# A change to a kernel

A Trainium2 kernel in Tile for eight cores. Each change is traced through the code before it is run; then its result is given, and at the end why.

## The inputs

From the reference program:

~~~python
D_MODEL = 1024
BATCH = 1
SEQ = 512
DEPTH = 2
N_MIXERS = 2
EPS = 1e-6
BLOCK = 128
RET_HEADS = D_MODEL // 256
RET_DK = 256
RET_DV = 2 * RET_DK
RET_QK = RET_HEADS * RET_DK
RET_V = RET_HEADS * RET_DV
RET_IN = 2 * RET_QK + 2 * RET_V
ROPE_BASE = 10000.0
SB_HEADS = D_MODEL // 64
SB_DH = 64
SB_IN = 3 * SB_HEADS * SB_DH
D_FF = 2816
CONV_W = 3
kernel_name = "hybrid_retention_stickbreaking_convffn"
_drawn_inputs = setup_float32
def setup_float32(seed: int = 0) -> dict:
    key = jax.random.key(0)
    ks = jax.random.split(key, 16)
    n_ret = (DEPTH + 1) // 2
    n_sb = DEPTH // 2
    nrm = lambda k, shape, fan_in: jax.random.normal(k, shape, jnp.float32) * fan_in ** -0.5
    gain = lambda k, shape: 1.0 + 0.02 * jax.random.normal(k, shape, jnp.float32)
    return {
        "x": jax.random.normal(ks[0], (BATCH, SEQ, D_MODEL), jnp.float32),
        "ret_norm": gain(ks[1], (n_ret, D_MODEL)),
        "ret_w_in": nrm(ks[2], (n_ret, D_MODEL, RET_IN), D_MODEL),
        "ret_w_out": nrm(ks[3], (n_ret, RET_V, D_MODEL), RET_V),
        "sb_norm": gain(ks[4], (n_sb, D_MODEL)),
        "sb_w_in": nrm(ks[5], (n_sb, D_MODEL, SB_IN), D_MODEL),
        "sb_w_out": nrm(ks[6], (n_sb, SB_HEADS * SB_DH, D_MODEL), SB_HEADS * SB_DH),
        "ffn_norm": gain(ks[7], (DEPTH, D_MODEL)),
        "ffn_w_up": nrm(ks[8], (DEPTH, D_MODEL, 2 * D_FF), D_MODEL),
        "ffn_conv_w": nrm(ks[9], (DEPTH, CONV_W, 2 * D_FF), CONV_W),
        "ffn_conv_b": 0.02 * jax.random.normal(ks[10], (DEPTH, 2 * D_FF), jnp.float32),
        "ffn_w_down": nrm(ks[11], (DEPTH, D_FF, D_MODEL), D_FF),
        "final_norm": gain(ks[12], (D_MODEL,)),
    }
def setup_float32(seed=0):
    import zlib
    import numpy as np
    out = dict(_drawn_inputs(seed))
    spreads = {}
    factors = {'sb_norm': 5.093, 'ffn_norm': 3.006, 'ffn_conv_b': 3.062, 'final_norm': 2.89}
    for name, (base, spread) in spreads.items():
        noise = np.random.default_rng([zlib.crc32(name.encode()), seed]).standard_normal(out[name].shape)
        drawn = base * np.exp(spread * noise) if base else spread * noise
        out[name] = __import__('jax').numpy.asarray(drawn.astype(out[name].dtype))
    for name, factor in factors.items():
        out[name] = (out[name] * factor).astype(out[name].dtype)
    return out
def setup_inputs():
    return {k: jnp.asarray(v).astype(jnp.bfloat16) for k, v in setup_float32(0).items()}
~~~

## The kernel

This version passes the check below.

~~~python
import ml_dtypes
import numpy as np
import concourse.bass as bass
from concourse import mybir
A = mybir.ActivationFunctionType
O = mybir.AluOpType
AX = mybir.AxisListType
F32 = mybir.dt.float32
B16 = mybir.dt.bfloat16
RANKS = ("core_a", "core_b", "hbm")
EPS = 1e-6
T = 256
E = 2
FT = (128, 128, 96)
def input_shard_spec():
    return {
        "x": (None, None, RANKS),
        "ret_norm": (None, RANKS),
        "sb_norm": (None, RANKS),
        "ffn_norm": (None, RANKS),
        "final_norm": (RANKS,),
        "ret_w_out": (None, RANKS, None),
        "sb_w_out": (None, RANKS, None),
        "ffn_w_down": (None, RANKS, None),
    }
def _tables():
    i = np.arange(128)
    ident = (i[:, None] == i[None, :]).astype(np.float32)
    after = -(i[:, None] > i[None, :]).astype(np.float32)
    mask = np.where(i[:, None] >= i[None, :], -1e30, 0.0).astype(np.float32)
    mats = np.concatenate([ident, after, -np.ones((128, 128)), mask, np.ones((128, 128))], 1)
    pos = np.arange(512, dtype=np.float64)
    freq = 10000.0 ** (-np.arange(0, 256, 2, dtype=np.float64) / 256)
    ang = freq[:, None] * pos[None, :]
    j = np.arange(512)
    dec = []
    for h in range(4):
        lg = np.log(1.0 - 2.0 ** (-5.0 - h))
        d = j[None, :] - i[:, None]
        dec.append(np.where(d >= 0, np.exp(np.maximum(d, 0) * lg) / 16.0, 0.0))
    b = lambda a: np.ascontiguousarray(a).astype(ml_dtypes.bfloat16)
    trig = np.concatenate([np.cos(ang), np.sin(ang)], 1)
    return b(mats), trig.astype(np.float32), np.stack(dec).astype(np.float32)
def kernel(tc, ins, outs):
    nc = tc.nc
    V, S, P, G = nc.vector, nc.scalar, nc.tensor, nc.gpsimd
    mats_d, trig_d, dec_d = _tables()
    mats_d = nc.inline_tensor(mats_d, "k_mats")
    trig_d = nc.inline_tensor(trig_d, "k_trig")
    dec_d = nc.inline_tensor(dec_d, "k_dec")
    with (
        tc.sbuf_pool(name="keep", bufs=1) as keep,
        tc.sbuf_pool(name="work", bufs=2) as work,
        tc.psum_pool(name="pmm", bufs=6) as pmm,
        tc.psum_pool(name="psm", bufs=2) as psm,
    ):
        def kt(shape, dt, name):
            return keep.tile(shape, dt, name=name)
        share = {"ab": "p1", "ex": "p2", "ll": "gf", "ob": "av"}
        def wt(shape, dt, name):
            return work.tile(shape, dt, name=name, tag=share.get(name, name))
        def bank(name="mm"):
            return pmm.tile([128, 2, T], F32, name=name, tag="mm")
        def small(shape, name, dt=F32):
            return psm.tile(shape, dt, name=name, tag="sm")
        xin = kt([128, 4, 128], B16, "xin")
        mats = kt([128, 5, 128], B16, "mats")
        xsrc = ins["x"][0].rearrange("(b p) f -> p b f", p=128)
        nc.sync.dma_start(out=xin[:, 0:2], in_=xsrc[:, 0:2])
        nc.scalar.preload_act_table_set("silu_and_others")
        nc.scalar.dma_start(out=mats[:], in_=mats_d[:, :].rearrange("p (m c) -> p m c", m=5))
        nc.sync.dma_start(out=xin[:, 2:4], in_=xsrc[:, 2:4])
        IDN, AFT, NEG, MSK, ONE = (mats[:, i, :] for i in range(5))
        gains = kt([128, 5], B16, "gains")
        gainf = kt([128, 5], F32, "gainf")
        def load_gain(c, after=None):
            g = (ins["ret_norm"][0], ins["ffn_norm"][0], ins["sb_norm"][0], ins["ffn_norm"][1], ins["final_norm"][:])[c]
            d = nc.scalar.dma_start(out=gains[:, c : c + 1], in_=g.rearrange("(p o) -> p o", o=1))
            if after is not None:
                sync_after(d, after)
            G.tensor_copy(gainf[:, c : c + 1], gains[:, c : c + 1])
        load_gain(0)
        pid = nc.sync.partition_id()
        head = nc.sync.snap(pid // 2)
        wr = kt([128, 8, 4, 256], B16, "wr")
        rw = ins["ret_w_in"][0].rearrange("(k p) c -> p k c", p=128)
        def sync_after(load, *others):
            for o in others:
                if o is not None:
                    tc.add_manual_dep(
                        load.ins, o.ins.name,
                        mybir.DependencyInfo(mybir.DependencyClass.Sync, mybir.DependencyReason.DATA),
                        reason="keep the DMA queues clear for the exchanges",
                    )
        def load_wr(j, after=None):
            off = (head * 256, 1024 + head * 256, 2048 + pid * 256, 4096 + pid * 256)[j]
            sync_after(nc.sync.dma_start(out=wr[:, :, j, :], in_=rw[:, :, bass.ds(off, 256)]), after)
        trig = kt([128, 2, 512], F32, "trig")
        dec = kt([128, 512], F32, "dec")
        wro = kt([128, 2, 1024], B16, "wro")
        crow = kt([16, 352], B16, "crow")
        conv = kt([128, 3, 16], F32, "conv")
        wup = [kt([128, 8, 2, 352], B16, f"wup{l}") for l in range(2)]
        wdn = [kt([128, 3, 1024], B16, f"wdn{l}") for l in range(2)]
        wsb = kt([128, 8, 3, 128], B16, "wsb")
        wso = kt([128, 1024], B16, "wso")
        def load(after, out, in_):
            d = nc.sync.dma_start(out=out, in_=in_)
            sync_after(d, after)
        def load_k(after):
            load_wr(1, after)
            load(after, trig[:], trig_d[:, :].rearrange("p (m c) -> p m c", m=2))
            load_wr(2, after)
            load_wr(3, after)
        def load_ret(after):
            for c in range(1, 5):
                load_gain(c, after)
            load(after, dec[:], dec_d[bass.ds(head, 1), :, :].rearrange("o p c -> p (o c)"))
            load(after, wro[:], ins["ret_w_out"][0].rearrange("(k p) c -> p k c", p=128))
            for l in range(2):
                for gv in range(2):
                    r = (l * 2 + gv) * 4
                    off = gv * 2816 + pid * 352
                    load(after, crow[r : r + 3, :], ins["ffn_conv_w"][l][:, bass.ds(off, 352)])
                    load(after, crow[r + 3 : r + 4, :], ins["ffn_conv_b"][l : l + 1, bass.ds(off, 352)])
        def load_up(l, kk, after):
            src = ins["ffn_w_up"][l].rearrange("(k p) c -> p k c", p=128)
            for gv in range(2):
                load(after, wup[l][:, kk, gv, :], src[:, kk, bass.ds(gv * 2816 + pid * 352, 352)])
        def load_down(l, after):
            src = ins["ffn_w_down"][l]
            load(after, wdn[l][:, 0:2, :], src[0:256, :].rearrange("(k p) c -> p k c", p=128))
            load(after, wdn[l][0:96, 2, :], src[256:352, :])
        def load_stick(j, after):
            if j < 3:
                src = ins["sb_w_in"][0].rearrange("(k p) c -> p k c", p=128)
                load(after, wsb[:, :, j, :], src[:, :, bass.ds(j * 1024 + pid * 128, 128)])
            else:
                load(after, wso[:], ins["sb_w_out"][0])
        half = kt([128, 2], F32, "nhalf")
        V.memset(half[:], -0.5)
        N_X = 18
        hs = [kt([128, T + E], B16, f"hs{h}") for h in range(2)]
        hr = [kt([128, 8, T + E], B16, f"hr{h}") for h in range(2)]
        as4 = [kt([128, 8, T + E], B16, f"as{h}") for h in range(2)]
        ar4 = [kt([128, 8, T + E], B16, f"ar{h}") for h in range(2)]
        shared = [t[:] for t in hr + ar4]
        xres = kt([128, 512], F32, "xres")
        qT = kt([128, 2, 512], B16, "qT")
        kT = kt([128, 2, 512], B16, "kT")
        vv = kt([128, 4, 256], B16, "vv")
        sqk = kt([128, 2, 2], F32, "sqk")
        steps = kt([128, 2, 2], F32, "steps")
        usb = [kt([128, 6, T + 2], F32, f"usb{h}") for h in range(2)]
        V.memset(usb[0][:, :, 0:2], 0.0)
        qS = kt([128, 2, 512], B16, "qS")
        G.memset(qS[:], 0.0)
        kS = kt([128, 512], B16, "kS")
        vS = kt([128, 4, 128], B16, "vS")
        with tc.collective(replica_groups=[list(range(8))], shared_outs=shared, sems=N_X) as cc:
            sems = list(cc.sems)
            todo = []
            def then_load(last):
                if todo:
                    for f, *a in todo.pop(0):
                        f(*a, last)
            def gather(dst, src):
                sem = sems.pop()
                inc = cc.remote_dma_broadcast_einops(dst, src, remote_sem=sem, repeat="R p f -> S p R f")
                cc.wait_inc(sem, inc, acquire=[dst])
            def alltoall(dst, src):
                sem = sems.pop()
                inc = cc.remote_dma_broadcast_einops(dst, src, remote_sem=sem, rearrange="R p S f -> S p R f")
                cc.wait_inc(sem, inc, acquire=[dst])
            def norm_scale(s, h):
                x = xres[:, h * T : (h + 1) * T]
                sq = wt([128, T], B16, "sq")
                V.tensor_mul(sq[:], x, x)
                S.activation(hs[h][:, 0:T], x, A.Copy, scale=gainf[:, s : s + 1])
                return sq
            def norm_send(h, sq):
                ps = small([128, 2], "ss")
                for b in range(2):
                    P.matmul(ps[:, b : b + 1], sq[:, b * 128 : (b + 1) * 128], ONE[:, 0:1], start=True, stop=True)
                last = V.tensor_copy(hs[h][:, T : T + 2], ps[:])
                gather(hr[h][:], hs[h][:])
                then_load(last)
            def meansq(h):
                st = wt([128, 2], F32, "st")
                V.tensor_reduce(st[:], hr[h][:, :, T : T + 2].rearrange("p r j -> p j r"), AX.X, O.add)
                V.tensor_scalar(st[:], st[:], 1.0 / 1024, EPS, O.mult, O.add)
                return st
            def rsqrt_of(h):
                st = meansq(h)
                rs = wt([128, 2], F32, "rs")
                G.tensor_tensor(rs[:], st[:], half[:], O.pow)
                return rs
            def spread(rs):
                hl = wt([128, 2, 2], B16, "rhl")
                V.tensor_copy(hl[:, 0, :], rs[:])
                V.tensor_sub(hl[:, 1, :], rs[:], hl[:, 0, :])
                ps = small([128, T], "rsp")
                for b in range(2):
                    for i in range(2):
                        P.matmul(ps[:, b * 128 : (b + 1) * 128], hl[:, i, b : b + 1].to_broadcast([128, 128]), IDN, start=i == 0, stop=i == 1)
                out = wt([128, T], F32, "rsb")
                S.copy(out[:], ps[:])
                return out
            def proj(ps, w, src, n=128):
                for k in range(8):
                    P.matmul(ps, w(k), src[:, k, 0:T], start=k == 0, stop=k == 7)
            def add_reduced(ps, h):
                x = xres[:, h * T : (h + 1) * T]
                V.tensor_add(x, ps, x)
            def retention(h):
                src = hr[h]
                t0 = h * T
                def rope(ps, dst):
                    p1 = wt([128, 2, T], F32, "p1")
                    p2 = wt([128, 2, T], F32, "p2")
                    V.tensor_mul(p1[:], ps[:], trig[:, :, t0 : t0 + T])
                    for m in range(2):
                        V.tensor_mul(p2[:, m, :], ps[:, m, :], trig[:, 1 - m, t0 : t0 + T])
                    V.tensor_sub(dst[:, 0, t0 : t0 + T], p1[:, 0, :], p1[:, 1, :])
                    V.tensor_add(dst[:, 1, t0 : t0 + T], p2[:, 0, :], p2[:, 1, :])
                bq = bank()
                for m in range(2):
                    proj(bq[:, m, :], lambda k: wr[:, k, 0, m * 128 : (m + 1) * 128], src)
                st = meansq(h)
                rs = wt([128, 2], F32, "rs")
                G.tensor_tensor(rs[:], st[:], half[:], O.pow)
                yield "q"
                rope(bq, qT)
                yield "rq"
                bk = bank()
                for m in range(2):
                    proj(bk[:, m, :], lambda k: wr[:, k, 1, m * 128 : (m + 1) * 128], src)
                V.tensor_scalar(steps[:, h, :], st[:], EPS, None, O.mult)
                V.tensor_mul(sqk[:, h, :], rs[:], rs[:])
                yield "k"
                rope(bk, kT)
                yield "rk"
                bv = bank()
                for b in range(2):
                    for k in range(8):
                        P.matmul(bv[:, b, :], src[:, k, b * 128 : (b + 1) * 128], wr[:, k, 2, :], start=k == 0, stop=k == 7)
                S.copy(vv[:, 2 * h : 2 * h + 2, :], bv[:])
                rsb = spread(rs)
                yield "v"
                bg = bank()
                for m in range(2):
                    proj(bg[:, m, :], lambda k: wr[:, k, 3, m * 128 : (m + 1) * 128], src)
                yield "g"
                gs = wt([128, 2, T], F32, "gs")
                gf = wt([128, 2, T], F32, "gf")
                V.tensor_mul(gf[:], bg[:], rsb[:].unsqueeze(1).to_broadcast([128, 2, T]))
                S.activation(gs[:], gf[:], A.Silu)
                yield "gf"
                nb = 2 * h + 2
                sc = wt([128, 4, T], B16, "sc")
                for sb in range(nb):
                    lo = max(sb * 128 - t0, 0)
                    ps = bank("scp")
                    for m in range(2):
                        P.matmul(ps[:, 0, lo:T], kT[:, m, sb * 128 : (sb + 1) * 128], qT[:, m, t0 + lo : t0 + T], start=m == 0, stop=m == 1)
                    off = t0 + lo - sb * 128
                    V.scalar_tensor_tensor(sc[:, sb, lo:T], ps[:, 0, lo:T], sqk[:, sb // 2, sb % 2 : sb % 2 + 1], dec[:, off : off + T - lo], O.mult, O.mult)
                yield "s"
                bo = bank()
                for m in range(2):
                    for sb in range(nb):
                        lo = max(sb * 128 - t0, 0)
                        P.matmul(bo[:, m, lo:T], vv[:, sb, m * 128 : (m + 1) * 128], sc[:, sb, lo:T], start=sb == 0, stop=sb == nb - 1)
                y = wt([128, 2, T], B16, "y")
                V.tensor_mul(y[:], bo[:], gs[:])
                osq = wt([128, 2, T], B16, "osq")
                S.activation(osq[:], bo[:], A.Square)
                yield "o"
                dst = as4[h]
                for b in range(2):
                    for n in range(2):
                        ps = bank()
                        pf = ps[:].rearrange("p a c -> p (a c)")
                        for m in range(2):
                            P.matmul(pf, y[:, m, b * 128 : (b + 1) * 128], wro[:, m, n * 512 : (n + 1) * 512], start=m == 0, stop=m == 1)
                        o = dst[:, n * 4 : n * 4 + 4, b * 128 : (b + 1) * 128]
                        last = (S.copy if n or h == 0 else V.tensor_copy)(o, pf.rearrange("p (d c) -> p d c", d=4))
                    if b == 0:
                        pss = small([128, 2], "oss")
                        for c in range(2):
                            for m in range(2):
                                P.matmul(pss[:, c : c + 1], osq[:, m, c * 128 : (c + 1) * 128], ONE[:, 0:1], start=m == 0, stop=m == 1)
                        V.tensor_copy(dst[:, :, T : T + 2], pss[:].unsqueeze(1).to_broadcast([128, 8, 2]))
                alltoall(ar4[h][:], dst[:])
                then_load(last)
                yield "end"
            def ret_reduce(h):
                rv = ar4[h]
                st = wt([128, 4, 2], F32, "st4")
                V.tensor_add(st[:], rv[:, 0:8:2, T : T + 2], rv[:, 1:8:2, T : T + 2])
                V.scalar_tensor_tensor(st[:], st[:], 1.0 / 512, steps[:, h : h + 1, :].to_broadcast([128, 4, 2]), O.mult, O.add)
                rs = wt([128, 4, 2], F32, "rs4")
                for b in range(2):
                    G.tensor_tensor(rs[:, :, b], st[:, :, b], half[:, 0:1].to_broadcast([128, 4]), O.pow)
                yield "p"
                dg = wt([128, 2, 4, 128], B16, "dg4")
                for b in range(2):
                    for hd in range(4):
                        V.tensor_scalar(dg[:, b, hd, :], IDN, rs[:, hd, b : b + 1], None, O.mult)
                yield "d"
                ps = bank()
                for b in range(2):
                    for r in range(8):
                        P.matmul(ps[:, 0, b * 128 : (b + 1) * 128], rv[:, r, b * 128 : (b + 1) * 128], dg[:, b, r // 2, :], start=r == 0, stop=r == 7)
                add_reduced(ps[:, 0, :], h)
                sq = norm_scale(1, h)
                yield "r"
                norm_send(h, sq)
                yield "end"
            def reduce(s, h):
                ps = bank()
                for r in range(8):
                    P.matmul(ps[:, 0, :], IDN, ar4[h][:, r, 0:T], start=r == 0, stop=r == 7)
                add_reduced(ps[:, 0, :], h)
                sq = norm_scale(s, h)
                yield "r"
                norm_send(h, sq)
                yield "end"
            def taps(m, n, l, gv, j):
                c = (l * 2 + gv) * 4 + j
                return conv[0:n, m, c : c + 1]
            def ffn(l, h):
                src = hr[h]
                u = usb[h]
                rsb = None
                ys = wt([128, 3, T], B16, "ys")
                held = []
                def mul():
                    if held:
                        m, n, sg, c = held.pop()
                        (G if m < 2 else V).tensor_mul(ys[0:n, m, :], sg[0:n], c[0:n])
                for m, n in enumerate(FT):
                    ps = bank()
                    for gv in range(2):
                        proj(ps[0:n, gv, :], lambda k: wup[l][:, k, gv, m * 128 : m * 128 + n], src)
                        if m == 2 and gv == 0:
                            yield "h"
                    yield "m"
                    if rsb is None:
                        rsb = spread(rsqrt_of(h))
                        yield "n"
                    j = slice(2 * m, 2 * m + 2)
                    cs = []
                    for gv in range(2):
                        i = 2 * m + gv
                        V.tensor_mul(u[0:n, i, 2 : 2 + T], ps[0:n, gv, :], rsb[0:n])
                        c0 = wt([128, T], F32, f"c0{gv}")
                        S.activation(c0[0:n], u[0:n, i, 2 : 2 + T], A.Identity, bias=taps(m, n, l, gv, 3), scale=taps(m, n, l, gv, 2))
                        cs.append(c0)
                    mul()
                    if m < 2:
                        t = wt([128, T], F32, "ct")
                        S.activation(t[0:n], u[0:n, 2 * m + 1, 0:T], A.Copy, scale=taps(m, n, l, 1, 0))
                    for d in (1, 2):
                        for gv in range(2):
                            if d == 2 and gv and m < 2:
                                G.tensor_add(cs[1][0:n], cs[1][0:n], t[0:n])
                                continue
                            V.scalar_tensor_tensor(
                                cs[gv][0:n], u[0:n, 2 * m + gv, 2 - d : 2 - d + T], taps(m, n, l, gv, 2 - d), cs[gv][0:n], O.mult, O.add
                            )
                    sg = wt([128, T], F32, "sg")
                    S.activation(sg[0:n], cs[0][0:n], A.Silu)
                    if h == 0:
                        G.tensor_copy(usb[1][0:n, j, 0:2], u[0:n, j, T : T + 2])
                    held.append((m, n, sg, cs[1]))
                    if m < 2:
                        mul()
                    yield "c"
                dst = as4[h]
                pss = [bank() for i in range(4)]
                def down(m, i):
                    n = FT[m]
                    for j in range(2):
                        d = 2 * i + j
                        P.matmul(pss[i][:, j, :], wdn[l][0:n, m, d * 128 : (d + 1) * 128], ys[0:n, m, :], start=m == 0 and j == 0, stop=m == 2 and j == 1)
                for i in range(4):
                    down(0, i)
                mul()
                for i in range(4):
                    down(1, i)
                yield "d"
                mul()
                for i in range(4):
                    down(2, i)
                    last = (V.tensor_copy if i % 2 else S.copy)(dst[:, 2 * i : 2 * i + 2, 0:T], pss[i][:])
                alltoall(ar4[h][:, :, 0:T], dst[:, :, 0:T])
                then_load(last)
                yield "end"
            def stick(h):
                src = hr[h]
                t0 = h * T
                nb = 2 * h + 2
                bqk = bank()
                for j in range(2):
                    proj(bqk[:, j, :], lambda k: wsb[:, k, j, :], src)
                rs = rsqrt_of(h)
                rsb = spread(rs)
                for hd in range(2):
                    hp = slice(hd * 64, hd * 64 + 64)
                    V.scalar_tensor_tensor(qS[hp, hd, t0 : t0 + T], bqk[hp, 0, :], 0.125, rsb[hp], O.mult, O.mult)
                V.tensor_mul(kS[:, t0 : t0 + T], bqk[:, 1, :], rsb[:])
                yield "qk"
                bv = bank()
                for b in range(2):
                    for k in range(8):
                        P.matmul(bv[:, 0, b * 128 : (b + 1) * 128], src[:, k, b * 128 : (b + 1) * 128], wsb[:, k, 2, :], start=k == 0, stop=k == 7)
                for b in range(2):
                    S.activation(vS[:, 2 * h + b, :], bv[:, 0, b * 128 : (b + 1) * 128], A.Copy, scale=rs[:, b : b + 1])
                yield "v"
                los = [max(sb * 128 - t0, 0) for sb in range(nb)]
                sp = wt([128, 4, 2, T], B16, "sp")
                ls = wt([128, 4, 2, T], B16, "ls")
                av = wt([128, 4, 2, T], B16, "av")
                zs = {}
                for sb in reversed(range(nb)):
                    ps = zs[sb] = bank("z")
                    lo = los[sb]
                    diag = sb * 128 >= t0
                    P.matmul(ps[:, :, lo:T], kS[:, sb * 128 : (sb + 1) * 128], qS[:, :, t0 + lo : t0 + T], start=True, stop=not diag)
                    if diag:
                        P.matmul(ps[:, :, lo : lo + 128], IDN, MSK.unsqueeze(1).to_broadcast([128, 2, 128]), start=False, stop=True)
                yield "z"
                lls = {}
                def chain(sb):
                    lo = los[sb]
                    z = zs[sb][:, :, lo:T]
                    ab = wt([128, 2, T], F32, "ab")[:, :, lo:T]
                    ex = wt([128, 2, T], F32, "ex")[:, :, lo:T]
                    ll = lls[sb] = wt([128, 2, T], F32, "ll")[:, :, lo:T]
                    S.activation(ab, z, A.Abs)
                    S.activation(ex, ab, A.Exp, scale=-1.0)
                    S.activation(ll, ex, A.Ln, bias=1.0)
                def soft(sb):
                    lo = los[sb]
                    z = zs[sb][:, :, lo:T]
                    V.scalar_tensor_tensor(sp[:, sb, :, lo:T], z, 0.0, lls[sb], O.max, O.add)
                    V.scalar_tensor_tensor(ls[:, sb, :, lo:T], z, 0.0, lls[sb], O.min, O.subtract)
                def logs(sb):
                    lo = los[sb]
                    ps = bank("la")
                    mm = [(IDN, ls, sb), (AFT, sp, sb)] + [(NEG, sp, j) for j in reversed(range(sb + 1, nb))]
                    for i, (w, r, j) in enumerate(mm):
                        P.matmul(ps[:, :, los[j] : T], w, r[:, j, :, los[j] : T], start=i == 0, stop=i == len(mm) - 1)
                    S.activation(av[:, sb, :, lo:T], ps[:, :, lo:T], A.Exp)
                for sb in reversed(range(nb)):
                    chain(sb)
                    yield "c"
                    soft(sb)
                    yield "f"
                    if sb < nb - 1:
                        logs(sb + 1)
                        yield "l"
                logs(0)
                yield "l"
                oT = wt([128, T], B16, "oT")
                po = psm.tile([64, 2, T], F32, name="po", tag="sm")
                for hd in range(2):
                    for sb in range(nb):
                        lo = los[sb]
                        P.matmul(po[:, hd, lo:T], vS[:, sb, hd * 64 : hd * 64 + 64], av[:, sb, hd, lo:T], start=sb == 0, stop=sb == nb - 1)
                    (S.copy if hd else V.tensor_copy)(oT[hd * 64 : hd * 64 + 64, :], po[:, hd, :])
                yield "o"
                dst = as4[h]
                for i in range(4):
                    ps = bank()
                    for j in range(2):
                        d = 2 * i + j
                        P.matmul(ps[:, j, :], wso[:, d * 128 : (d + 1) * 128], oT[:], start=True, stop=True)
                    last = (S.copy if i % 2 else V.tensor_copy)(dst[:, 2 * i : 2 * i + 2, 0:T], ps[:])
                alltoall(ar4[h][:, :, 0:T], dst[:, :, 0:T])
                then_load(last)
                yield "end"
            def final(h):
                rd = bank()
                for r in range(8):
                    P.matmul(rd[:, 0, :], IDN, ar4[h][:, r, 0:T], start=r == 0, stop=r == 7)
                add_reduced(rd[:, 0, :], h)
                x = xres[:, h * T : (h + 1) * T]
                xg = wt([128, T], B16, "xg")
                S.activation(xg[:], x, A.Copy, scale=gainf[:, 4:5])
                sq = wt([128, T], B16, "sq")
                V.tensor_mul(sq[:], x, x)
                yield "r"
                ps = small([128, 2, 128], "xo", B16)
                for b in range(2):
                    P.transpose(ps[:, b, :], xg[:, b * 128 : (b + 1) * 128], IDN)
                S.copy(hs[h][:, 0:256], ps[:].rearrange("p b f -> p (b f)"))
                norm_send(h, sq)
                yield "t"
                rs = rsqrt_of(h)
                ob = wt([128, 2, 8, 128], B16, "ob")
                for b in range(2):
                    if b:
                        V.tensor_scalar(ob[:, b], hr[h][:, :, b * 128 : (b + 1) * 128], rs[:, b : b + 1], None, O.mult)
                    else:
                        S.activation(ob[:, b], hr[h][:, :, b * 128 : (b + 1) * 128], A.Copy, scale=rs[:, b : b + 1])
                    (nc.sync if b else nc.scalar).dma_start(
                        out=outs[0][0, h * T + b * 128 : h * T + (b + 1) * 128, :],
                        in_=ob[:, b].rearrange("p r f -> p (r f)"),
                    )
                yield "end"
            cold = bank("cold")
            def warm(n):
                for i in range(n):
                    P.matmul(cold[:, 0, :], IDN, mats[:, 0:2, :].rearrange("p a c -> p (a c)"), start=True, stop=True)
            streams = {}
            def go(script):
                for step in script.split():
                    name, to = step.split(".")
                    at = next(streams[name])
                    assert at == to, (step, at)
            todo += [
                [(load_k,)],
                [(load_ret,), (load_up, 0, slice(0, 8))],
                [(load_down, 0)],
                [(load_stick, 0)],
                [(load_stick, 1)],
                [(load_stick, 2)],
                [(load_stick, 3)],
                [(load_up, 1, slice(0, 4))],
                [(load_up, 1, slice(4, 8))],
                [(load_down, 1)],
            ]
            load_wr(0)
            warm(4)
            for h in range(2):
                ps = small([128, T], "xt", B16)
                for b in range(2):
                    P.transpose(ps[:, b * 128 : (b + 1) * 128], xin[:, 2 * h + b, :], IDN)
                V.tensor_copy(xres[:, h * T : (h + 1) * T], ps[:])
                sq = norm_scale(0, h)
                warm(4)
                norm_send(h, sq)
            warm(8)
            order = tc.manual_schedule(engines={mybir.EngineType.PE, mybir.EngineType.Activation, mybir.EngineType.DVE})
            with order:
                streams.update(
                    ra=retention(0), rb=retention(1), x1=ret_reduce(0), y1=ret_reduce(1),
                    fa=ffn(0, 0), fb=ffn(0, 1), x2=reduce(2, 0), y2=reduce(2, 1),
                    sa=stick(0), sb=stick(1), x3=reduce(3, 0), y3=reduce(3, 1),
                    ga=ffn(1, 0), gb=ffn(1, 1), x4=final(0), y4=final(1),
                )
                go("ra.q ra.rq ra.k ra.rk ra.v ra.g ra.gf")
                pc = small([128, 3, 16], "pc", B16)
                for m, n in enumerate(FT):
                    P.transpose(pc[0:n, m, :], crow[:, m * 128 : m * 128 + n], IDN[0:16, 0:16])
                V.tensor_copy(conv[:, 0:2, :], pc[:, 0:2, :])
                V.tensor_copy(conv[0:96, 2, :], pc[0:96, 2, :])
                go("ra.s rb.q ra.o rb.rq rb.k ra.end rb.rk rb.v rb.g x1.p rb.gf x1.d rb.s x1.r rb.o x1.end rb.end")
                go("fa.m fa.n y1.p fa.c y1.d fa.m fa.c fa.h y1.r fa.m y1.end fa.c fa.d")
                go("fb.m fb.n fa.end fb.c fb.m fb.c fb.h x2.r fb.m x2.end fb.c")
                nc.scalar.preload_act_table_set("natural_log_exp_and_others")
                go("fb.d sa.qk fb.end")
                go("sa.v sa.z sa.c sa.f sa.c y2.r y2.end sa.f sa.l sa.l sb.qk sb.v sa.o sb.z sb.c sa.end")
                go("sb.f sb.c sb.f sb.l sb.c sb.f sb.l sb.c x3.r x3.end sb.f sb.l sb.l")
                nc.scalar.preload_act_table_set("silu_and_others")
                go("sb.o sb.end ga.m ga.n ga.c ga.m ga.c ga.h y3.r ga.m y3.end ga.c ga.d")
                go("gb.m gb.n ga.end gb.c gb.m gb.c gb.h x4.r gb.m x4.t gb.c gb.d gb.end x4.end y4.r y4.t y4.end")
~~~

## The check

Each version is built for the chip and then run in the instruction-level simulator with its race detector on. The run must end, and the outputs must be finite and agree with the reference within bounds. A version can fail by a data race, a semaphore race, a deadlock, NaN or inf, wrong values, a read of memory that it has not written, or a refusal by the build. The simulator fills memory that was never written with NaN and refuses most reads of bytes that still belong to an earlier tile. Tile gives a tile its slot at its first write; tiles of one tag take their slots in the order in which the code first writes them, while other ready work may be reordered; a deadlock over slots is found when the kernel is built. The race detector takes semaphore waits and drains, with what follows from them, as order. Queue order serves between TensorE's matmuls and transposes, except in the row-tile case below; on another engine it does not order a compute instruction's write after an earlier compute instruction's read, whatever the distance. It also counts as data races, when nothing orders them, two engines on one PSUM bank and 32-partition quadrant, reads included; two matmuls from different row tiles of one tiling mode into one bank and quadrant; and two Pool instructions in which different Q7 cores both read or both write the same 16 partitions, the cores being counted from each operand's start partition. A wait on an engine's compute instruction covers its earlier compute instructions. Most reads of SBUF or PSUM bytes last written under another tensor's name are refused, padding included.

## Change 1, to the kernel above

~~~diff
--- before.py
+++ after.py
@@ -78,8 +78,8 @@
             d = nc.scalar.dma_start(out=gains[:, c : c + 1], in_=g.rearrange("(p o) -> p o", o=1))
             if after is not None:
                 sync_after(d, after)
-            G.tensor_copy(gainf[:, c : c + 1], gains[:, c : c + 1])
         load_gain(0)
+        G.tensor_copy(gainf[:, 0:1], gains[:, 0:1])
         pid = nc.sync.partition_id()
         head = nc.sync.snap(pid // 2)
         wr = kt([128, 8, 4, 256], B16, "wr")
@@ -182,7 +182,7 @@
                 ps = small([128, 2], "ss")
                 for b in range(2):
                     P.matmul(ps[:, b : b + 1], sq[:, b * 128 : (b + 1) * 128], ONE[:, 0:1], start=True, stop=True)
-                last = V.tensor_copy(hs[h][:, T : T + 2], ps[:])
+                last = S.copy(hs[h][:, T : T + 2], ps[:])
                 gather(hr[h][:], hs[h][:])
                 then_load(last)
             def meansq(h):
@@ -332,51 +332,64 @@
             def ffn(l, h):
                 src = hr[h]
                 u = usb[h]
-                rsb = None
                 ys = wt([128, 3, T], B16, "ys")
-                held = []
-                def mul():
-                    if held:
-                        m, n, sg, c = held.pop()
-                        (G if m < 2 else V).tensor_mul(ys[0:n, m, :], sg[0:n], c[0:n])
-                for m, n in enumerate(FT):
-                    ps = bank()
-                    for gv in range(2):
+                def up(m, gvs, ps):
+                    n = FT[m]
+                    for gv in gvs:
                         proj(ps[0:n, gv, :], lambda k: wup[l][:, k, gv, m * 128 : m * 128 + n], src)
-                        if m == 2 and gv == 0:
-                            yield "h"
-                    yield "m"
-                    if rsb is None:
-                        rsb = spread(rsqrt_of(h))
-                        yield "n"
-                    j = slice(2 * m, 2 * m + 2)
-                    cs = []
+                def evac(m, ps):
+                    n = FT[m]
                     for gv in range(2):
                         i = 2 * m + gv
                         V.tensor_mul(u[0:n, i, 2 : 2 + T], ps[0:n, gv, :], rsb[0:n])
                         c0 = wt([128, T], F32, f"c0{gv}")
                         S.activation(c0[0:n], u[0:n, i, 2 : 2 + T], A.Identity, bias=taps(m, n, l, gv, 3), scale=taps(m, n, l, gv, 2))
                         cs.append(c0)
-                    mul()
-                    if m < 2:
+                    if h == 0:
+                        G.tensor_copy(usb[1][0:n, 2 * m : 2 * m + 2, 0:2], u[0:n, 2 * m : 2 * m + 2, T : T + 2])
+                def conv_glu(m):
+                    n = FT[m]
+                    cg, cv = cs[2 * m : 2 * m + 2]
+                    if m == 0:
                         t = wt([128, T], F32, "ct")
-                        S.activation(t[0:n], u[0:n, 2 * m + 1, 0:T], A.Copy, scale=taps(m, n, l, 1, 0))
+                        S.activation(t[0:n], u[0:n, 1, 0:T], A.Copy, scale=taps(m, n, l, 1, 0))
                     for d in (1, 2):
-                        for gv in range(2):
-                            if d == 2 and gv and m < 2:
-                                G.tensor_add(cs[1][0:n], cs[1][0:n], t[0:n])
+                        for gv, c in ((0, cg), (1, cv)):
+                            if d == 2 and gv and m == 0:
+                                G.tensor_add(c[0:n], c[0:n], t[0:n])
                                 continue
                             V.scalar_tensor_tensor(
-                                cs[gv][0:n], u[0:n, 2 * m + gv, 2 - d : 2 - d + T], taps(m, n, l, gv, 2 - d), cs[gv][0:n], O.mult, O.add
+                                c[0:n], u[0:n, 2 * m + gv, 2 - d : 2 - d + T], taps(m, n, l, gv, 2 - d), c[0:n], O.mult, O.add
                             )
                     sg = wt([128, T], F32, "sg")
-                    S.activation(sg[0:n], cs[0][0:n], A.Silu)
-                    if h == 0:
-                        G.tensor_copy(usb[1][0:n, j, 0:2], u[0:n, j, T : T + 2])
-                    held.append((m, n, sg, cs[1]))
-                    if m < 2:
-                        mul()
-                    yield "c"
+                    S.activation(sg[0:n], cg[0:n], A.Silu)
+                    return lambda: (V if m else G).tensor_mul(ys[0:n, m, :], sg[0:n], cv[0:n])
+                cs = []
+                ps = [bank()]
+                up(0, (0, 1), ps[0])
+                yield "m"
+                rsb = spread(rsqrt_of(h))
+                yield "n"
+                evac(0, ps[0])
+                yield "e"
+                conv_glu(0)()
+                yield "c"
+                ps.append(bank())
+                up(1, (0, 1), ps[1])
+                yield "m"
+                evac(1, ps[1])
+                yield "e"
+                ps.append(bank())
+                up(2, (0,), ps[2])
+                yield "h"
+                up(2, (1,), ps[2])
+                yield "m"
+                conv_glu(1)()
+                yield "c"
+                evac(2, ps[2])
+                yield "e"
+                mul = conv_glu(2)
+                yield "c"
                 dst = as4[h]
                 pss = [bank() for i in range(4)]
                 def down(m, i):
@@ -384,13 +397,10 @@
                     for j in range(2):
                         d = 2 * i + j
                         P.matmul(pss[i][:, j, :], wdn[l][0:n, m, d * 128 : (d + 1) * 128], ys[0:n, m, :], start=m == 0 and j == 0, stop=m == 2 and j == 1)
-                for i in range(4):
-                    down(0, i)
-                mul()
-                for i in range(4):
-                    down(1, i)
+                for m in range(2):
+                    for i in range(4):
+                        down(m, i)
                 yield "d"
-                mul()
                 for i in range(4):
                     down(2, i)
                     last = (V.tensor_copy if i % 2 else S.copy)(dst[:, 2 * i : 2 * i + 2, 0:T], pss[i][:])
@@ -511,9 +521,11 @@
                     )
                 yield "end"
             cold = bank("cold")
+            still = kt([128, T], B16, "still")
+            V.memset(still[:], 0.0)
             def warm(n):
                 for i in range(n):
-                    P.matmul(cold[:, 0, :], IDN, mats[:, 0:2, :].rearrange("p a c -> p (a c)"), start=True, stop=True)
+                    P.matmul(cold[:, 0, :], still[:, 0:128], still[:], start=True, stop=True)
             streams = {}
             def go(script):
                 for step in script.split():
@@ -533,16 +545,17 @@
                 [(load_down, 1)],
             ]
             load_wr(0)
-            warm(4)
+            warm(12)
             for h in range(2):
                 ps = small([128, T], "xt", B16)
                 for b in range(2):
                     P.transpose(ps[:, b * 128 : (b + 1) * 128], xin[:, 2 * h + b, :], IDN)
                 V.tensor_copy(xres[:, h * T : (h + 1) * T], ps[:])
                 sq = norm_scale(0, h)
-                warm(4)
+                if h == 0:
+                    warm(4)
                 norm_send(h, sq)
-            warm(8)
+            warm(6)
             order = tc.manual_schedule(engines={mybir.EngineType.PE, mybir.EngineType.Activation, mybir.EngineType.DVE})
             with order:
                 streams.update(
@@ -555,15 +568,16 @@
                 pc = small([128, 3, 16], "pc", B16)
                 for m, n in enumerate(FT):
                     P.transpose(pc[0:n, m, :], crow[:, m * 128 : m * 128 + n], IDN[0:16, 0:16])
+                V.tensor_copy(gainf[:, 1:5], gains[:, 1:5])
                 V.tensor_copy(conv[:, 0:2, :], pc[:, 0:2, :])
                 V.tensor_copy(conv[0:96, 2, :], pc[0:96, 2, :])
                 go("ra.s rb.q ra.o rb.rq rb.k ra.end rb.rk rb.v rb.g x1.p rb.gf x1.d rb.s x1.r rb.o x1.end rb.end")
-                go("fa.m fa.n y1.p fa.c y1.d fa.m fa.c fa.h y1.r fa.m y1.end fa.c fa.d")
-                go("fb.m fb.n fa.end fb.c fb.m fb.c fb.h x2.r fb.m x2.end fb.c")
+                go("fa.m fa.n y1.p fa.e fa.c y1.d fa.m fa.e fa.h y1.r fa.m y1.end fa.c fa.e fa.c fa.d")
+                go("fb.m fb.n fa.end fb.e fb.c fb.m fb.e fb.h x2.r fb.m x2.end fb.c fb.e fb.c")
                 nc.scalar.preload_act_table_set("natural_log_exp_and_others")
                 go("fb.d sa.qk fb.end")
                 go("sa.v sa.z sa.c sa.f sa.c y2.r y2.end sa.f sa.l sa.l sb.qk sb.v sa.o sb.z sb.c sa.end")
                 go("sb.f sb.c sb.f sb.l sb.c sb.f sb.l sb.c x3.r x3.end sb.f sb.l sb.l")
                 nc.scalar.preload_act_table_set("silu_and_others")
-                go("sb.o sb.end ga.m ga.n ga.c ga.m ga.c ga.h y3.r ga.m y3.end ga.c ga.d")
-                go("gb.m gb.n ga.end gb.c gb.m gb.c gb.h x4.r gb.m x4.t gb.c gb.d gb.end x4.end y4.r y4.t y4.end")
+                go("sb.o sb.end ga.m ga.n ga.e ga.c ga.m ga.e ga.h y3.r ga.m y3.end ga.c ga.e ga.c ga.d")
+                go("gb.m gb.n ga.end gb.e gb.c gb.m gb.e gb.h x4.r gb.m x4.t gb.c gb.e gb.c gb.d gb.end x4.end y4.r y4.t y4.end")
~~~

### Trace

1. The hunks in order, without judgement.
 - a: `load_gain` loses its `G.tensor_copy`; one Pool copy of column 0 stays. Touches `gainf`, `gains`.
 - b: `norm_send` evacuates "ss" PSUM with `S.copy` into `hs[h][:, T : T + 2]`.
 - c: `ffn` is split into `up`, `evac`, `conv_glu`. Touches `u`, tags "c00", "c01", "ct", "sg", `ys`, the "mm" banks and the halo copy to `usb[1]`.
 - d: the down projection: `down(0)` and `down(1)` in one nest, both old `mul()` calls gone.
 - e: new tile `still` [128, 256] bf16, memset by DVE; `warm` reads it.
 - f: warm counts 12, 4, 6.
 - g: `V.tensor_copy(gainf[:, 1:5], gains[:, 1:5])` in the manual schedule.
 - h: scripts gain `e` steps.

2. Hunk a and g: are columns 1 to 4 of `gainf` written before they are read? `gains[:, 1:5]` is loaded by `load_ret`, the second entry of `todo`, popped by `norm_send(1, sq)` before the manual schedule. The DVE copy follows `go("ra.q ... ra.gf")`. The first reader of column 1 is `norm_scale(1, h)` in `x1.r`, which comes in the next `go`. Column 4 is read in `final`, and column 0 is copied by Pool before `norm_scale(0, h)`. All four loads precede the copy in the code, so Tile gives the copy their waits. The bf16 to fp32 copy is legal in SBUF on DVE. Closed.

3. Hunk b: ScalarE reads PSUM and writes bf16 SBUF, which the engine may do. `hs[h][:, 0:T]` is also written by ScalarE, and `gather` reads the whole tile after both, so Tile's tracking orders it. `last` is now a ScalarE instruction; `sync_after` uses only `o.ins`, and the load waits on that instruction. In `final`, columns 0:256 come from `S.copy` and 256:258 from this copy, so nothing in the source is left unwritten. Closed.

4. Hunk e and f: who writes `still` before the matmul? `V.memset(still[:], 0.0)` precedes every `warm` in the code, covering [128, 256]. The matmul has a stationary `still[:, 0:128]` and a moving operand of 256 columns, giving a 256-column fp32 output in `cold[:, 0, :]`, half a bank. `IDN` no longer feeds it, and `mats` still reaches the transposes through its DMA dependency. `cold` is never read. Growth is 512 bytes per partition, small. Closed.

5. Hunk h: do the yields match the scripts? The new `ffn` yields m, n, e, c, m, e, h, m, c, e, c, d, end. Script for `fa`: m, n, e, c, m, e, h, m, c, e, c, d, then `fa.end` in the next line. `fb`: m, n, e, c, m, e, h, m, c, e, c, d, end. `ga` reads m, n, e, c, m, e, h, m, c, e, c, d, end, and `gb` the same. The assertion `at == to` holds throughout.

6. Hunk c, slots. Tags "c00" and "c01" have two buffers. Trip 0: `evac(0)` writes generation 0, read by `conv_glu(0)`, with the Pool multiply last on "c01". Trip 1: `evac(1)` takes generation 1. `conv_glu(1)()` then uses it. Trip 2: `evac(2)` takes generation 2 in the slot of generation 0, whose readers all come earlier. The order on each in-order engine puts the freeing instruction first, so no cycle appears. For "mm", `ps[0]` is freed after `evac(0)`; `ps[1]` and `ps[2]` overlap at most as two banks, and four `pss` come after. Six buffers suffice within a stream. A neighbour, `fb.m`, allocates one while four `pss` of `fa` are live: five, plus the bank of `y1.r`, already drained. No wait cycle.

7. Hunk c, indices. `cs` is appended in the order gate 0, value 0, gate 1, value 1, gate 2, value 2, so `cs[2 * m : 2 * m + 2]` gives the right pair at m = 0, 1 and 2. The value tap for m = 0 at d = 2 comes from `t` through Pool; for m = 1 and 2 it comes from `V.scalar_tensor_tensor`. At d = 1 the slice is `u[..., 1 : 257]`, at d = 2 `0 : 256`. The halo copy to `usb[1]` now sits in `evac` and reads `T : T + 2`, written just before. `rsb` is a local of the generator seen by the closure, bound before `evac(0)` runs. Closed.

8. Hunk c and d, the writes of `ys`. `conv_glu(m)` returns `lambda: (V if m else G).tensor_mul(ys[0:n, m, :], ...)`, so nothing is written to `ys` until the lambda is called. At m = 0: `conv_glu(0)()`, called. At m = 1: `conv_glu(1)()`, called. At m = 2: `mul = conv_glu(2)`, which binds the lambda without a call. Does a later line call it? The old code had `mul()` between `down(0, i)` and `down(1, i)`, and again after `yield "d"`; both are minus lines. The lines left after `yield "c"` are `dst`, `pss`, `def down`, the nest of `down(m, i)` for m in 0, 1, `yield "d"`, then `down(2, i)`, the evacuation and `alltoall`. None says `mul()`. So the lambda is dropped.

9. What does `down(2, i)` read? With n = 96 its moving operand is `ys[0:96, 2, :]`, bytes 1024 to 1535 of each partition of the tile. `ys` is `wt([128, 3, T], B16, "ys")`, tag "ys", two slots, shared with no other name. The first `ys` gets its slot from the Pool multiply on row 0; row 2 has no writer in any stream. For `fa` the slot is fresh, and those bytes have been written by nobody, so the matmul reads never-written memory. The same holds for `fb` in the second slot; `ga` and `gb` would then meet slots whose row 2 was never written either. The memory holds NaN by the simulator's fill, so any tolerance of the read would put NaN through the accumulation into `pss`, then `as4[0]`.

10. Is this met on every schedule? The missing call is in the program text, so no order supplies it. It occurs in the first FFN stream, at `fa.end`, ahead of all later uses. Earlier places, steps 2 to 7, gave nothing that fails first.

11. Weighing: the certain fault is that `ys[0:96, 2, :]` is read by `down(2, i)` without a writer. It is primarily a read of unwritten memory; NaN in the sums would be its consequence if the read itself were let through. The forecast is a failure by a read of memory that was never written.

Verdict before the run: it reads memory that it has not written, or goes out of bounds (chance of passing: 2 in 100).

### Result

The version read memory that it had not written, or went out of bounds.

~~~text
concourse.bass_interp.WorkerFailure: Worker process crashed during simulation: 1 (exit code 1), 3 (exit code 1), 4 (exit code 1), 5 (exit code 1), 7 (exit code 1), 8 (exit code 1)
Worker 1 raised RuntimeError: Attempt to read data for sbuf tensor ys_587 (id: 75) accessed memory that's uninitialized
(The other workers' errors are in this exception's `raised`, and on stderr.)
~~~

## Trying a fix

Steps 8 and 9 found it: `ys_587` in the message is the `ys` tile whose row 2 `down(2, i)` reads although `mul = conv_glu(2)` is never called. The repair must write `ys[0:96, 2, :]` first; a call after `yield "d"` keeps the original place.

~~~diff
--- before.py
+++ after.py
@@ -402,4 +402,5 @@
                         down(m, i)
                 yield "d"
+                mul()
                 for i in range(4):
                     down(2, i)
~~~

The call makes DVE write the 96 partitions of row 2 before `down(2, i)` in all four FFN streams. Its operands `sg` and `cv` stay held until `fa.end`, which the script puts before `fb.e`, so each two-buffer tag can still recycle; `ga` and `gb` go alike. No tile or bank is added. What remains is a fault in the new split or the ScalarE evacuation that the early stop hid; the recount shows none. Chance of passing: 90 in 100.

The patched version passed the check.

The pass confirms that the uncalled lambda was the only fault the check could see; the patched version was not run on a chip. It cures the fault. The first try's "keeps the original place" is false: the first `mul()`, before the `down(1, i)` loop, wrote row 2, and the one after `yield "d"` found `held` empty. In `fa` the multiply now stands after `fb.n`'s work on VectorE, giving up that earlier place.

## Why change 1 failed

The rule comes from the check's text: a version can fail by a read of memory that it has not written. By the code, `mul` is bound and never called, and a closure that is not called writes nothing. Before the change, `held` kept the third tile's operands and the `mul()` between the `down(0, i)` and `down(1, i)` loops popped them, so row 2 was written before `down(2, i)`.

A chip would be harmed too (not run): by the code, 96 of the 352 channels would enter the down projection as whatever SBUF held, giving wrong output.

The trace in hindsight. Step 8 decided it: it followed each lambda from `conv_glu` and found that `mul = conv_glu(2)` "binds the lambda without a call". Step 9 carried it to the read, and its bytes 1024 to 1535 hold: 256 bf16 elements are 512 bytes, and row 2 starts at 1024. The result confirms the tensor and the kind of fault. The patched version differs only by that call and passes, which agrees with steps 2 to 7 in the simulator on the batched gain copy, the ScalarE evacuation, `still`, the script order, the slots and the indices, without testing any of them alone.

To carry over. When a change turns a multiply into a returned closure and moves its calls, check for every index that the closure is actually called before the first read of its output row, not merely bound to a name.
